# A change to a kernel

A Trainium2 kernel in Tile for eight cores. Each change is traced through the code before it is run; then its result is given, and at the end why.

## The inputs

From the reference program:

~~~python
D_MODEL = 1024
BATCH = 1
SEQ = 1024
DEPTH = 1
N_META = 16
HG_HEADS = 8
HG_DK = 128
HG_DV = D_MODEL // HG_HEADS
HG_KWIDTH = HG_HEADS * HG_DK
HG_VWIDTH = HG_HEADS * HG_DV
CHUNK = 64
SUB = 16
POOL_WINDOWS = (2, 4, 8, 16)
POOL_GROUPS = len(POOL_WINDOWS)
POOL_WIDTH = D_MODEL
POOL_GDIM = POOL_WIDTH // POOL_GROUPS
EPS = 1e-6
IN_SIZES = (HG_KWIDTH, HG_KWIDTH, HG_VWIDTH, HG_VWIDTH, POOL_WIDTH, POOL_WIDTH, D_MODEL, D_MODEL)
IN_COLS = sum(IN_SIZES)
kernel_name = 'hybrid_hgrn2_pool_block'
_drawn_inputs = setup_float32
def setup_float32(seed: int = 0) -> dict:
    key = jax.random.key(0)
    ks = jax.random.split(key, 13)
    nrm = jax.random.normal
    d = D_MODEL
    f32 = jnp.float32
    return {
        'x': nrm(ks[0], (BATCH, SEQ, d), f32),
        'meta_tokens': nrm(ks[1], (N_META, d), f32),
        'norm_w': 1.0 + 0.02 * nrm(ks[2], (DEPTH, d), f32),
        'w_in': nrm(ks[3], (DEPTH, d, IN_COLS), f32) * d ** -0.5,
        'b_in': 0.01 * nrm(ks[4], (DEPTH, IN_COLS), f32),
        'lb_logits': 0.1 * nrm(ks[5], (DEPTH + 1, HG_KWIDTH), f32),
        'hg_norm_w': 1.0 + 0.02 * nrm(ks[6], (DEPTH, HG_VWIDTH), f32),
        'pool_w': nrm(ks[7], (DEPTH, POOL_GROUPS, POOL_GDIM, POOL_GDIM), f32) * POOL_GDIM ** -0.5,
        'pool_scale': 1.0 + 0.02 * nrm(ks[8], (DEPTH, POOL_WIDTH), f32),
        'w_down_hg': nrm(ks[9], (DEPTH, HG_VWIDTH, d), f32) * HG_VWIDTH ** -0.5,
        'w_down_pool': nrm(ks[10], (DEPTH, POOL_WIDTH, d), f32) * POOL_WIDTH ** -0.5,
        'w_out': nrm(ks[11], (DEPTH, d, d), f32) * d ** -0.5,
        'final_norm_w': 1.0 + 0.02 * nrm(ks[12], (d,), f32),
    }
def setup_float32(seed=0):
    import zlib
    import numpy as np
    out = dict(_drawn_inputs(seed))
    spreads = {}
    factors = {'meta_tokens': 4.583,
     'norm_w': 3.662,
     'b_in': 6.119,
     'hg_norm_w': 8.0,
     'pool_scale': 8.0,
     'final_norm_w': 2.89}
    for name, (base, spread) in spreads.items():
        noise = np.random.default_rng([zlib.crc32(name.encode()), seed]).standard_normal(out[name].shape)
        drawn = base * np.exp(spread * noise) if base else spread * noise
        out[name] = jnp.asarray(drawn.astype(out[name].dtype))
    for name, factor in factors.items():
        out[name] = (out[name] * factor).astype(out[name].dtype)
    return out
def setup_inputs():
    return {k: jnp.asarray(v).astype(jnp.bfloat16) for k, v in setup_float32(0).items()}
~~~

## The kernel

This version passes the check below. Lines that stand in the diff are not repeated here, as marked.

~~~python
import numpy as np
import concourse.bass as bass
import concourse.tile as tile
from concourse import mybir
F32 = mybir.dt.float32
BF = mybir.dt.bfloat16
I32 = mybir.dt.int32
AF = mybir.ActivationFunctionType
OP = mybir.AluOpType
PSUM = bass.MemoryType.PSUM
GROUPS = [list(range(8))]
EPS = 1e-6
SEG = dict(q=0, fz=1, iv=2, gh=3, u=4, gp=5, mh=6, mp=7)
# ... lines 14 to 357 stand in the diff
~~~

## The check

Each version is built for the chip and then run in the instruction-level simulator with its race detector on. The run must end, and the outputs must be finite and agree with the reference within bounds. A version can fail by a data race, a semaphore race, a deadlock, NaN or inf, wrong values, a read of memory that it has not written, or a refusal by the build. The simulator fills memory that was never written with NaN and refuses most reads of bytes that still belong to an earlier tile. Tile gives a tile its slot at its first write; tiles of one tag take their slots in the order in which the code first writes them, while other ready work may be reordered; a deadlock over slots is found when the kernel is built.

## Change 1, to the kernel above

~~~diff
--- before.py
+++ after.py
@@ -14,344 +14,406 @@
 def input_shard_spec():
     ax = ("core_a", "core_b", "hbm")
     return {
-        "x": (None, ax, None),
         "lb_logits": (None, ax),
         "hg_norm_w": (None, ax),
+        "pool_scale": (None, ax),
     }
-def _masks():
+def _consts():
     s = np.arange(128)[:, None] % 32
     t = np.arange(32)[None, :]
-    out = np.zeros((128, 6, 32), np.float32)
-    out[:, 0] = s == t
+    m6 = np.zeros((128, 6, 32), np.float32)
+    m6[:, 0] = s == t
     for i, m in enumerate((1, 2, 4, 8, 16)):
-        out[:, i + 1] = (s // (2 * m) == t // (2 * m)) & (s % (2 * m) < m) & (t % (2 * m) >= m)
-    return out
+        m6[:, i + 1] = (s // (2 * m) == t // (2 * m)) & (s % (2 * m) < m) & (t % (2 * m) >= m)
+    p = np.arange(128)
+    pair = (p[:, None] % 64 == p[None, :] % 64).astype(np.float32) / 1024
+    return np.eye(128, dtype=np.float32), m6.reshape(128, 192), pair
 def kernel(tc, ins, outs):
     nc = tc.nc
     out = outs[0]
     with (
         tc.sbuf_pool(name="sb", bufs=1) as sb,
-        tc.tile_pool(name="psp", bufs=8, space=PSUM) as psp,
+        tc.tile_pool(name="psp", bufs=4, space=PSUM) as psp,
     ):
         def T(shape, dt, name, tag=None, bufs=1):
             return sb.tile(shape, dt, name=name, tag=tag or name, bufs=bufs)
-        def PS(shape=(128, 512), dt=F32):
-            return psp.tile(list(shape), dt, name="ps", tag="ps")
+        def PP(shape=(128, 512), dt=F32):
+            return psp.tile(list(shape), dt, name="pp", tag="pp", bufs=4)
+        def PA(shape=(128, 512), dt=F32):
+            return psp.tile(list(shape), dt, name="pa", tag="pa", bufs=4)
         pid = nc.sync.partition_id()
         off = nc.sync.snap(pid * 128)
-        hT = T([128, 8, 8, 128], BF, "hT")
-        U = T([128, 8, 144], BF, "U")
-        GP = T([128, 8, 128], BF, "GP")
-        MH = T([128, 8, 128], BF, "MH")
-        MP = T([128, 8, 128], BF, "MP")
-        OG = T([128, 8, 128], BF, "OG")
-        FIN = T([128, 8, 1024], BF, "FIN")
+        toff = nc.sync.snap(pid * 64)
+        hT = [[T([128, 8, 4, 64], BF, f"hT{h}{q}") for q in range(2)] for h in range(2)]
+        X1 = [T([128, 8, 144], BF, f"X1{h}") for h in range(2)]
+        X2 = [T([128, 8, 2, 64], BF, f"X2{h}") for h in range(2)]
+        OG = [T([128, 8, 64], BF, f"OG{h}") for h in range(2)]
+        FIN = [T([128, 8, 512], BF, f"FIN{h}") for h in range(2)]
         xt = T([128, 1024], BF, "xt")
-        xm = T([16, 1024], BF, "xm")
-        nc.sync.dma_start(xt[:], ins["x"][0, :, :])
-        nc.scalar.dma_start(xm[:], ins["meta_tokens"][:, :])
+        for h in range(2):
+            nc.sync.dma_start(xt[64 * h:64 * h + 64, :], ins["x"][0, bass.ds(toff + 512 * h, 64), :])
         vecs = T([27, 128], BF, "vecs")
         nc.sync.dma_start(vecs[0:8, :], ins["b_in"][0, :].rearrange("(s c) -> s c", s=8)[:, bass.ds(off, 128)])
-        nc.scalar.dma_start(vecs[8:16, :], ins["norm_w"][0, :].rearrange("(s c) -> s c", s=8))
-        nc.scalar.dma_start(vecs[16:24, :], ins["pool_scale"][0, :].rearrange("(s c) -> s c", s=8))
-        nc.scalar.dma_start(vecs[24:26, :], ins["lb_logits"][:, :])
-        nc.scalar.dma_start(vecs[26:27, :], ins["hg_norm_w"][:, :])
-        ident_d = nc.inline_tensor(np.eye(128, dtype=np.float32), name="ident_c")
-        mask_d = nc.inline_tensor(_masks().reshape(128, 192), name="mask_c")
+        nc.sync.dma_start(vecs[8:16, :], ins["norm_w"][0, :].rearrange("(s c) -> s c", s=8))
+        nc.sync.dma_start(vecs[16:17, :], ins["pool_scale"][:, :])
+        nc.sync.dma_start(vecs[17:19, :], ins["lb_logits"][:, :])
+        nc.sync.dma_start(vecs[19:20, :], ins["hg_norm_w"][:, :])
+        xm = T([16, 1024], BF, "xm")
+        nc.sync.dma_start(xm[:], ins["meta_tokens"][:, :])
+        c_id, c_mask, c_pair = _consts()
         ident = T([128, 128], BF, "ident")
-        nc.gpsimd.dma_start(ident[:], ident_d[:, :])
+        nc.gpsimd.dma_start(ident[:], nc.inline_tensor(c_id, name="ident_c")[:, :])
         masks = T([128, 6, 32], F32, "masks")
-        nc.gpsimd.dma_start(masks[:], mask_d[:, :].rearrange("p (l t) -> p l t", l=6))
+        nc.gpsimd.dma_start(masks[:].rearrange("p l t -> p (l t)"), nc.inline_tensor(c_mask, name="mask_c")[:, :])
+        pair = T([128, 128], F32, "pair")
+        nc.gpsimd.dma_start(pair[:], nc.inline_tensor(c_pair, name="pair_c")[:, :])
         w = {}
         w_in = ins["w_in"][0, :, :].rearrange("(k p) n -> p k n", p=128)
-        def load_seg(s):
+        def after(ld, trig):
+            if trig is not None:
+                tc.add_manual_dep(ld.ins, trig.ins.name, mybir.DependencyInfo(mybir.DependencyClass.Sync, mybir.DependencyReason.DATA), reason="loads behind the send")
+        def load_seg(s, trig=None):
             w[s] = T([128, 8, 128], BF, "w_" + s)
-            nc.sync.dma_start(w[s][:], w_in[:, :, bass.ds(off + SEG[s] * 1024, 128)])
-        for s in ("fz", "iv", "q", "u", "gp", "gh", "mh", "mp"):
+            after(nc.sync.dma_start(w[s][:], w_in[:, :, bass.ds(off + SEG[s] * 1024, 128)]), trig)
+        for s in ("fz", "q", "gh"):
             load_seg(s)
         ivb = T([128, 128], BF, "ivb")
         nc.sync.dma_start(ivb[:], ins["b_in"][0:1, bass.ds(off + SEG["iv"] * 1024, 128)].partition_broadcast(128))
-        pw = T([128, 4, 2, 256], BF, "pw")
-        nc.sync.dma_start(pw[:], ins["pool_w"][0, :, :, :].rearrange("g (c p) d -> p g c d", p=128))
-        wd = {}
-        for nm in ("w_down_pool", "w_down_hg", "w_out"):
-            wd[nm] = T([128, 8, 1024], BF, nm)
-            src = ins[nm][0, :, :].rearrange("(k p) n -> p k n", p=128)
-            for hh in range(2):
-                nc.sync.dma_start(wd[nm][:, 4 * hh:4 * hh + 4, :], src[:, 4 * hh:4 * hh + 4, :])
-        fnw = T([128, 1024], BF, "fnw")
-        nc.sync.dma_start(fnw[:], ins["final_norm_w"][:].unsqueeze(0).partition_broadcast(128))
         with tc.collective(
             replica_groups=GROUPS,
-            shared_outs=[hT[:], U[:], GP[:], MH[:], MP[:], OG[:], FIN[:]],
-            sems=7,
+            shared_outs=[t[:] for g in (hT[0], hT[1], X1, X2, OG, FIN) for t in g],
+            sems=12,
         ) as cc:
-            s_h, s_u, s_gp, s_mh, s_mp, s_og, s_fin = cc.sems
-            def a2a(dst, src, sem):
-                n = cc.remote_dma_broadcast_einops(dst[:], src[:], remote_sem=sem, rearrange="R p S f -> S p R f")
+            s_h, s_x1, s_x2, s_og, s_fin = cc.sems[0:4], cc.sems[4:6], cc.sems[6:8], cc.sems[8:10], cc.sems[10:12]
+            def a2a(dst, src, sem, pat="R p S f -> S p R f"):
+                n = cc.remote_dma_broadcast_einops(dst[:], src[:], remote_sem=sem, rearrange=pat)
                 cc.wait_inc(sem, n, acquire=[dst[:]])
-            pv = PS((128, 32), BF)
-            nc.tensor.transpose(pv[:, 0:27], vecs[:], ident[0:27, 0:27])
-            vt = T([128, 27], F32, "vt")
-            nc.vector.tensor_copy(vt[:], pv[:, 0:27])
-            def bias(s):
-                return vt[:, SEG[s]:SEG[s] + 1]
-            nbfz = T([128, 1], F32, "nbfz")
-            nc.vector.tensor_scalar_mul(nbfz[:], bias("fz"), -1.0)
-            def rms_rows(xin, n, tag):
-                scr = T([n, 1024], BF, "scr" + tag, "scr")
+            def stats(xin, n, width, tag):
+                scr = T([n, width], BF, "scr" + tag, "scr", 2)
                 ss = T([n, 1], F32, "ss" + tag)
                 nc.scalar.activation(scr[:], xin, AF.Square, accum_out=ss[:])
-                ms = T([n, 1], F32, "ms" + tag)
-                nc.vector.tensor_scalar(ms[:], ss[:], 1.0 / 1024, EPS, OP.mult, OP.add)
+                return ss
+            def rsqrt_act(ms, n, tag):
                 rt = T([n, 1], F32, "rt" + tag)
-                nc.scalar.activation(rt[:], ms[:], AF.Sqrt)
+                nc.scalar.activation(rt[:], ms, AF.Sqrt)
                 rr = T([n, 1], F32, "rr" + tag)
                 nc.vector.reciprocal(rr[:], rt[:])
                 return rr
-            rr = rms_rows(xt[:], 128, "x")
-            xs = T([128, 1024], BF, "xs", "xs")
+            def rsqrt_newton(xx, shape, tag):
+                xh = T(shape, F32, "nh" + tag)
+                nc.vector.tensor_scalar_mul(xh[:], xx[:], -0.5)
+                sh = T(shape, I32, "ni" + tag)
+                nc.vector.tensor_scalar(sh[:], xx[:].bitcast(I32), 1, None, OP.logical_shift_right)
+                y = T(shape, F32, "ny" + tag)
+                nc.vector.tensor_scalar(y[:].bitcast(I32), sh[:], -1, 0x5F3759DF, OP.mult, OP.add)
+                t = T(shape, F32, "nt" + tag)
+                for _ in range(3):
+                    nc.vector.tensor_tensor(t[:], y[:], y[:], OP.mult)
+                    nc.vector.tensor_tensor(t[:], t[:], xh[:], OP.mult)
+                    nc.vector.scalar_tensor_tensor(y[:], t[:], 1.5, y[:], OP.add, OP.mult)
+                return y
+            warm = T([1, 1], F32, "warm")
+            nc.vector.memset(warm[:], 1.0)
+            nc.scalar.activation(warm[:], warm[:], AF.Sqrt)
+            def rms(xin, n, tag):
+                ss = stats(xin, n, 1024, tag)
+                ms = T([n, 1], F32, "ms" + tag)
+                nc.vector.tensor_scalar(ms[:], ss[:], 1.0 / 1024, EPS, OP.mult, OP.add)
+                return rsqrt_act(ms[:], n, tag)
+            rr = rms(xt[:], 128, "x")
+            xs = T([128, 1024], BF, "xs")
             nc.vector.tensor_scalar_mul(xs[:], xt[:], rr[:])
-            ptx = PS((128, 8, 128), BF)
-            for k in range(8):
-                nc.tensor.transpose(ptx[:, k, :], xs[:, 128 * k:128 * k + 128], ident[:])
-            mine = T([128, 8, 128], BF, "mine")
-            nw_b = vt[:, 8:16].unsqueeze(2).broadcast_to([128, 8, 128])
-            nc.vector.tensor_tensor(mine[:], ptx[:], nw_b, OP.mult)
-            n = cc.remote_dma_broadcast_einops(hT[:], mine[:], remote_sem=s_h, repeat="R p k t -> S p R k t")
-            cc.wait_inc(s_h, n, acquire=[hT[:]])
-            rm = rms_rows(xm[:], 16, "m")
+            pv = PA((128, 20), BF)
+            nc.tensor.transpose(pv[:], vecs[0:20, :], ident[0:20, 0:20])
+            vt = T([128, 20], F32, "vt")
+            nc.vector.tensor_copy(vt[:], pv[:])
+            def bias(s):
+                return vt[:, SEG[s]:SEG[s] + 1]
+            mine = [[T([128, 4, 64], BF, f"mine{h}{q}") for q in range(2)] for h in range(2)]
+            ptx = [PP((128, 4, 128), BF) for _ in range(2)]
+            trig = None
+            for q in range(2):
+                for k in range(4):
+                    nc.tensor.transpose(ptx[q][:, k, :], xs[:, 128 * (4 * q + k):128 * (4 * q + k) + 128], ident[:])
+            order = ((0, 0), (0, 1), (1, 0), (1, 1))
+            for i, (h, q) in enumerate(order):
+                nc.vector.tensor_tensor(mine[h][q][:], ptx[q][:, :, 64 * h:64 * h + 64], vt[:, 8 + 4 * q:12 + 4 * q].unsqueeze(2).broadcast_to([128, 4, 64]), OP.mult)
+            trigs = []
+            for i, (h, q) in enumerate(order):
+                n = cc.remote_dma_broadcast_einops(hT[h][q][:], mine[h][q][:], remote_sem=s_h[i], repeat="R p k t -> S p R k t")
+                trigs.append(cc.last_trigger)
+                cc.wait_inc(s_h[i], n, acquire=[hT[h][q][:]])
+            for s, tg in (("iv", trigs[0]), ("u", trigs[1]), ("gp", trigs[1]), ("mh", trigs[2]), ("mp", trigs[2])):
+                load_seg(s, tg)
+            pw = T([128, 4, 2, 256], BF, "pw")
+            after(nc.sync.dma_start(pw[:], ins["pool_w"][0, :, :, :].rearrange("g (c p) d -> p g c d", p=128)), trigs[3])
+            wd = {}
+            for nm in ("w_down_pool", "w_down_hg", "w_out"):
+                wd[nm] = T([128, 8, 1024], BF, nm)
+                src = ins[nm][0, :, :].rearrange("(k p) n -> p k n", p=128)
+                for hh in range(4):
+                    after(nc.sync.dma_start(wd[nm][:, 2 * hh:2 * hh + 2, :], src[:, 2 * hh:2 * hh + 2, :]), trigs[3])
+            xr = [T([128, 512], BF, f"xr{h}") for h in range(2)]
+            fnw = T([128, 512], BF, "fnw")
+            for nh in range(2):
+                ps_, cs_ = slice(64 * nh, 64 * nh + 64), slice(512 * nh, 512 * nh + 512)
+                for h in range(2):
+                    after(nc.sync.dma_start(xr[h][ps_, :], ins["x"][0, bass.ds(toff + 512 * h, 64), cs_]), trigs[3])
+                after(nc.sync.dma_start(fnw[ps_, :], ins["final_norm_w"][cs_].unsqueeze(0).partition_broadcast(64)), trigs[3])
+            rm = rms(xm[:], 16, "m")
             xms = T([16, 1024], BF, "xms")
             nc.vector.tensor_scalar_mul(xms[:], xm[:], rm[:])
-            ptm = PS((128, 8, 16), BF)
+            ptm = PA((128, 8, 16), BF)
             for k in range(8):
                 nc.tensor.transpose(ptm[:, k, :], xms[:, 128 * k:128 * k + 128], ident[0:16, 0:16])
             hTm = T([128, 8, 16], BF, "hTm")
             nc.vector.tensor_tensor(hTm[:], ptm[:], vt[:, 8:16].unsqueeze(2).broadcast_to([128, 8, 16]), OP.mult)
+            nbfz = T([128, 1], F32, "nbfz")
+            nc.vector.tensor_scalar_mul(nbfz[:], bias("fz"), -1.0)
             d01 = T([128, 1], F32, "d01")
-            nc.vector.tensor_tensor(d01[:], vt[:, 25:26], vt[:, 24:25], OP.subtract)
+            nc.vector.tensor_tensor(d01[:], vt[:, 18:19], vt[:, 17:18], OP.subtract)
             oml = T([128, 1], F32, "oml")
             nc.scalar.activation(oml[:], d01[:], AF.Sigmoid)
             noml = T([128, 1], F32, "noml")
             nc.vector.tensor_scalar_mul(noml[:], oml[:], -1.0)
+            def mm(ps, s, h, ks):
+                for k in ks:
+                    nc.tensor.matmul(ps[:], w[s][:, k, :], hT[h][k // 4][:, :, k % 4, :], start=k == 0, stop=k == 7)
             def proj(s, h):
-                ps = PS()
-                for k in range(8):
-                    nc.tensor.matmul(ps[:], w[s][:, k, :], hT[:, 4 * h:4 * h + 4, k, :], start=k == 0, stop=k == 7)
+                ps = PP()
+                mm(ps, s, h, range(8))
                 return ps
             def proj_meta(s):
-                ps = PS((128, 16))
+                ps = PA((128, 16))
                 for k in range(8):
                     nc.tensor.matmul(ps[:], w[s][:, k, :], hTm[:, k, :], start=k == 0, stop=k == 7)
                 return ps
-            sn = T([128, 1040], F32, "sn", "A4")
-            f = T([128, 1040], F32, "f")
-            K0 = T([128, 1040], BF, "K0")
-            pm = proj_meta("fz")
-            nc.scalar.activation(sn[:, 1024:1040], pm[:], AF.Sigmoid, bias=nbfz[:], scale=-1.0)
-            for h in range(2):
-                ps = proj("fz", h)
-                nc.scalar.activation(sn[:, 512 * h:512 * h + 512], ps[:], AF.Sigmoid, bias=nbfz[:], scale=-1.0)
-            nc.vector.tensor_scalar(f[:], sn[:], noml[:], 1.0, OP.mult, OP.add)
-            nc.vector.tensor_scalar_mul(K0[:], sn[:], oml[:])
-            V = T([128, 8, 128], BF, "V")
+            first = ("fz", "q", "gh")
+            n_of = (528, 512)
+            sn = [T([128, n_of[h]], F32, f"sn{h}") for h in range(2)]
+            f = [T([128, n_of[h]], F32, f"f{h}") for h in range(2)]
+            K0 = [T([128, n_of[h]], BF, f"K0{h}") for h in range(2)]
+            Q0 = [T([128, 512], BF, f"Q0{h}") for h in range(2)]
+            V = [T([128, 4, 128], BF, f"V{h}") for h in range(2)]
             Vm = T([16, 128], BF, "Vm")
-            pvm = PS((16, 128))
-            for k in range(8):
-                nc.tensor.matmul(pvm[:], hTm[:, k, :], w["iv"][:, k, :], start=k == 0, stop=k == 7)
-            nc.vector.tensor_tensor(Vm[:], pvm[:], ivb[0:16, :], OP.add)
-            for h in range(2):
-                ps = PS((128, 4, 128))
+            G = [T([128, 512], BF, f"G{h}") for h in range(2)]
+            Sf = {}
+            Sb = [T([128, 4, 128], BF, f"Sb{h}") for h in range(2)]
+            uh = [T([128, 8, 144], BF, f"uh{h}") for h in range(2)]
+            def silu(ps, s, dst):
+                sg = T([128, 512], F32, "sg", "sg", 2)
+                nc.scalar.activation(sg[:], ps[:], AF.Sigmoid, bias=bias(s))
+                nc.vector.scalar_tensor_tensor(dst, ps[:], bias(s), sg[:], OP.add, OP.mult)
+            def front(h):
+                if h == 0:
+                    ps = {s: PP() for s in first}
+                    for s in first:
+                        mm(ps[s], s, h, range(4))
+                    pm = proj_meta("fz")
+                    nc.scalar.activation(sn[0][:, 512:528], pm[:], AF.Sigmoid, bias=nbfz[:], scale=-1.0)
+                    for s in first:
+                        mm(ps[s], s, h, range(4, 8))
+                else:
+                    ps = {}
+                    for s in ("fz", "q"):
+                        ps[s] = proj(s, h)
+                nc.scalar.activation(sn[h][:, 0:512], ps["fz"][:], AF.Sigmoid, bias=nbfz[:], scale=-1.0)
+                nc.vector.tensor_scalar(f[h][:], sn[h][:], noml[:], 1.0, OP.mult, OP.add)
+                nc.vector.tensor_scalar_mul(K0[h][:], sn[h][:], oml[:])
+                nc.scalar.activation(Q0[h][:], ps["q"][:], AF.Identity, bias=bias("q"))
+                if h == 0:
+                    pvm = PA((16, 128))
+                    for k in range(8):
+                        nc.tensor.matmul(pvm[:], hTm[:, k, :], w["iv"][:, k, :], start=k == 0, stop=k == 7)
+                    nc.vector.tensor_tensor(Vm[:], pvm[:], ivb[0:16, :], OP.add)
+                pv = PP((128, 4, 128))
                 for j in range(4):
                     for k in range(8):
-                        nc.tensor.matmul(ps[:, j, :], hT[:, 4 * h + j, k, :], w["iv"][:, k, :], start=k == 0, stop=k == 7)
-                nc.vector.tensor_tensor(V[:, 4 * h:4 * h + 4, :], ps[:], ivb[:].unsqueeze(1).broadcast_to([128, 4, 128]), OP.add)
-            Q0 = T([128, 1024], BF, "Q0")
-            for h in range(2):
-                ps = proj("q", h)
-                nc.scalar.activation(Q0[:, 512 * h:512 * h + 512], ps[:], AF.Identity, bias=bias("q"))
-            uh = T([128, 8, 144], BF, "uh")
-            pm = proj_meta("u")
-            nc.scalar.activation(uh[:, 0, 0:16], pm[:], AF.Identity, bias=bias("u"))
-            for h in range(2):
-                ps = proj("u", h)
-                nc.scalar.activation(uh[:, 4 * h:4 * h + 4, 16:144], ps[:].rearrange("p (j t) -> p j t", j=4), AF.Identity, bias=bias("u"))
-            nc.vector.tensor_copy(uh[:, 1:8, 0:16], uh[:, 0:7, 128:144])
-            a2a(U, uh, s_u)
-            def gate_silu(s, dst):
-                for h in range(2):
-                    ps = proj(s, h)
-                    sg = sb.tile([128, 512], F32, name="sg", tag="sg", bufs=2)
-                    nc.scalar.activation(sg[:], ps[:], AF.Sigmoid, bias=bias(s))
-                    nc.vector.scalar_tensor_tensor(dst[:, 512 * h:512 * h + 512], ps[:], bias(s), sg[:], OP.add, OP.mult)
-            gpl = T([128, 1024], BF, "gpl", "xs")
-            gate_silu("gp", gpl)
-            gps = T([128, 8, 128], BF, "gps")
-            psc = T([128, 1], F32, "psc")
-            psc_b = T([128, 1], BF, "psc_b")
-            nc.sync.dma_start(psc_b[:], ins["pool_scale"][0, bass.ds(off, 128)].unsqueeze(1))
-            nc.vector.tensor_copy(psc[:], psc_b[:])
-            nc.vector.tensor_scalar_mul(gps[:].rearrange("p a b -> p (a b)"), gpl[:], psc[:])
-            a2a(GP, gps, s_gp)
-            G = T([128, 1024], BF, "G")
-            gate_silu("gh", G)
-            for s, dst, sem in (("mh", MH, s_mh), ("mp", MP, s_mp)):
-                loc = T([128, 8, 128], BF, "l" + s)
-                for h in range(2):
-                    ps = proj(s, h)
-                    nc.scalar.activation(loc[:, 4 * h:4 * h + 4, :], ps[:].rearrange("p (j t) -> p j t", j=4), AF.Sigmoid, bias=bias(s))
-                a2a(dst, loc, sem)
-            psA = [PS((128, 2, 8, 32)) for _ in range(3)]
-            def small(lvl, Qs, Ks):
-                for c in range(8):
-                    for g in range(4):
-                        o0 = 128 * c + 32 * g
-                        nc.tensor.matmul(psA[lvl // 2][32 * g:32 * g + 32, lvl % 2, c, :], Ks[:, o0:o0 + 32], Qs[:, o0:o0 + 32], start=True, stop=True, tile_position=(0, 32 * g))
-            small(0, Q0, K0)
-            Qm = T([128, 1024], BF, "Q1")
-            nc.vector.tensor_tensor(Qm[:], Q0[:], f[:, 0:1024], OP.mult)
-            Km = K0
-            Tm = f
-            nb = 1040
-            AT = T([128, 8, 128], BF, "AT")
-            nc.gpsimd.memset(AT[:], 0.0)
-            for i, m in enumerate((1, 2, 4, 8, 16, 32, 64)):
-                if m <= 16:
-                    small(i + 1, Qm, Km)
-                elif m == 32:
-                    p32 = PS((128, 8, 32))
-                    for c in range(8):
+                        nc.tensor.matmul(pv[:, j, :], hT[h][k // 4][:, 2 * j:2 * j + 2, k % 4, :], w["iv"][:, k, :], start=k == 0, stop=k == 7)
+                nc.vector.tensor_tensor(V[h][:], pv[:], ivb[:].unsqueeze(1).broadcast_to([128, 4, 128]), OP.add)
+                if h == 1:
+                    ps["gh"] = proj("gh", h)
+                silu(ps["gh"], "gh", G[h][:])
+            def attention(h):
+                n = n_of[h]
+                bA = PA((128, 4, 4, 32))
+                bB = PA((128, 3, 4, 32))
+                bC = PA((128, 4, 64))
+                def small(lvl, Qs, Ks):
+                    dst = bA[:, lvl] if lvl < 4 else bB[:, lvl - 4]
+                    for c in range(4):
+                        for g in range(4):
+                            o0 = 128 * c + 32 * g
+                            nc.tensor.matmul(dst[32 * g:32 * g + 32, c, :], Ks[:, o0:o0 + 32], Qs[:, o0:o0 + 32], start=True, stop=True, tile_position=(0, 32 * g))
+                small(0, Q0[h], K0[h])
+                Qm = T([128, 512], BF, f"Q1_{h}", "Qn", 5)
+                nc.vector.tensor_tensor(Qm[:], Q0[h][:], f[h][:, 0:512], OP.mult)
+                Km, Tm = K0[h], f[h]
+                AT = T([128, 4, 128], BF, f"AT{h}")
+                nc.gpsimd.memset(AT[:], 0.0)
+                K16 = None
+                for i, m in enumerate((1, 2, 4, 8, 16, 32, 64)):
+                    if m <= 16:
+                        small(i + 1, Qm, Km)
+                    elif m == 32:
+                        for c in range(4):
+                            for g in (0, 2):
+                                o0 = 128 * c + 32 * g
+                                nc.tensor.matmul(bB[32 * g:32 * g + 32, 2, c, :], Km[:, o0:o0 + 32], Qm[:, o0 + 32:o0 + 64], start=True, stop=True, tile_position=(0, 32 * g))
                         for g in (0, 2):
-                            o0 = 128 * c + 32 * g
-                            nc.tensor.matmul(p32[32 * g:32 * g + 32, c, :], Km[:, o0:o0 + 32], Qm[:, o0 + 32:o0 + 64], start=True, stop=True, tile_position=(0, 32 * g))
-                    for g in (0, 2):
-                        nc.scalar.copy(AT[32 * g:32 * g + 32, :, 32 * g + 32:32 * g + 64], p32[32 * g:32 * g + 32, :, :])
-                else:
-                    p64 = PS((128, 8, 64))
-                    for c in range(8):
-                        o0 = 128 * c
-                        nc.tensor.matmul(p64[0:64, c, :], Km[:, o0:o0 + 64], Qm[:, o0 + 64:o0 + 128], start=True, stop=True)
-                    nc.scalar.copy(AT[0:64, :, 64:128], p64[0:64, :, :])
-                nk = 1040 if m <= 8 else 1024
-                Qn = T([128, 1024], BF, f"Q{2 * m}", "Qn", 4)
-                Kn = T([128, 1040], BF, f"K{2 * m}", "Kn", 5)
-                q4 = lambda t: t[:, 0:1024].rearrange("p (b two m) -> p b two m", two=2, m=m)
-                k4 = lambda t: t[:, 0:nk].rearrange("p (b two m) -> p b two m", two=2, m=m)
-                tv = Tm[:, 0:nk // m].rearrange("p (b two) -> p b two", two=2)
-                nq = 1024 // (2 * m)
-                nc.vector.tensor_tensor(q4(Qn)[:, :, 1, :], q4(Qm)[:, :, 1, :], tv[:, 0:nq, 0:1].broadcast_to([128, nq, m]), OP.mult)
-                nc.scalar.copy(q4(Qn)[:, :, 0, :], q4(Qm)[:, :, 0, :])
-                nc.gpsimd.tensor_tensor(k4(Kn)[:, :, 0, :], k4(Km)[:, :, 0, :], tv[:, :, 1:2].broadcast_to([128, nk // (2 * m), m]), OP.mult)
-                nc.vector.tensor_copy(k4(Kn)[:, :, 1, :], k4(Km)[:, :, 1, :])
-                if m == 8:
-                    K16 = Kn
-                Tn = T([128, nk // (2 * m)], F32, f"T{2 * m}")
-                nc.gpsimd.tensor_tensor(Tn[:], tv[:, :, 0], tv[:, :, 1], OP.mult)
-                Qm, Km, Tm = Qn, Kn, Tn
-            am = [T([128, 2, 8, 32], BF, f"am{j}") for j in range(3)]
-            for j in range(3):
-                nc.vector.tensor_tensor(am[j][:].rearrange("p l c t -> p (l c) t").rearrange("p (l c) t -> p l c t", l=2), psA[j][:], masks[:, 2 * j:2 * j + 2, :].unsqueeze(2).broadcast_to([128, 2, 8, 32]), OP.mult)
-            nc.vector.tensor_tensor(am[0][:], am[0][:], am[1][:], OP.add)
-            nc.vector.tensor_tensor(am[0][:], am[0][:], am[2][:], OP.add)
-            for g in range(4):
-                sl = slice(32 * g, 32 * g + 32)
-                nc.vector.tensor_tensor(AT[sl, :, sl], am[0][sl, 0, :, :], am[0][sl, 1, :, :], OP.add)
-            pkt = PS((128, 8, 128), BF)
-            for c in range(8):
-                nc.tensor.transpose(pkt[:, c, :], Km[:, 128 * c:128 * c + 128], ident[:])
-            KT = T([128, 8, 128], BF, "KT")
-            nc.scalar.copy(KT[:], pkt[:])
-            pkm = PS((16, 128), BF)
-            nc.tensor.transpose(pkm[:], K16[:, 1024:1040], ident[:])
-            KTm = T([16, 128], BF, "KTm")
-            nc.vector.tensor_copy(KTm[:], pkm[:])
-            Sf = [T([128, 128], F32, f"S{c}") for c in range(8)]
-            Sb = T([128, 8, 128], BF, "Sb")
-            ps0 = PS((128, 128))
-            nc.tensor.matmul(ps0[:], KTm[:], Vm[:], start=True, stop=True)
-            nc.vector.tensor_copy(Sf[0][:], ps0[:])
-            nc.scalar.copy(Sb[:, 0, :], Sf[0][:])
-            pds = [PS((128, 4, 128)) for _ in range(2)]
-            for c in range(7):
-                nc.tensor.matmul(pds[c // 4][:, c % 4, :], KT[:, c, :], V[:, c, :], start=True, stop=True)
-            for c in range(7):
-                nc.vector.scalar_tensor_tensor(Sf[c + 1][:], Sf[c][:], Tm[:, c:c + 1], pds[c // 4][:, c % 4, :], OP.mult, OP.add)
-                nc.scalar.copy(Sb[:, c + 1, :], Sf[c + 1][:])
-            og = T([128, 8, 128], BF, "og")
-            for h in range(2):
-                po = PS((128, 4, 128))
-                for j in range(4):
-                    c = 4 * h + j
-                    nc.tensor.matmul(po[:, j, :], AT[:, c, :], V[:, c, :], start=True, stop=False)
-                    nc.tensor.matmul(po[:, j, :], Qm[:, 128 * c:128 * c + 128], Sb[:, c, :], start=False, stop=True)
+                            nc.scalar.copy(AT[32 * g:32 * g + 32, :, 32 * g + 32:32 * g + 64], bB[32 * g:32 * g + 32, 2, :, :])
+                    else:
+                        for c in range(4):
+                            o0 = 128 * c
+                            nc.tensor.matmul(bC[0:64, c, :], Km[:, o0:o0 + 64], Qm[:, o0 + 64:o0 + 128], start=True, stop=True)
+                        nc.scalar.copy(AT[0:64, :, 64:128], bC[0:64, :, :])
+                    nk = n if m <= 8 else 512
+                    Qn = T([128, 512], BF, f"Q{2 * m}_{h}", "Qn", 5)
+                    Kn = T([128, 528], BF, f"K{2 * m}_{h}", "Kn", 6)
+                    q4 = lambda t: t[:, 0:512].rearrange("p (b two m) -> p b two m", two=2, m=m)
+                    k4 = lambda t: t[:, 0:nk].rearrange("p (b two m) -> p b two m", two=2, m=m)
+                    tv = Tm[:, 0:nk // m].rearrange("p (b two) -> p b two", two=2)
+                    nq = 512 // (2 * m)
+                    nc.vector.tensor_tensor(q4(Qn)[:, :, 1, :], q4(Qm)[:, :, 1, :], tv[:, 0:nq, 0:1].broadcast_to([128, nq, m]), OP.mult)
+                    nc.scalar.copy(q4(Qn)[:, :, 0, :], q4(Qm)[:, :, 0, :])
+                    nc.gpsimd.tensor_tensor(k4(Kn)[:, :, 0, :], k4(Km)[:, :, 0, :], tv[:, :, 1:2].broadcast_to([128, nk // (2 * m), m]), OP.mult)
+                    nc.vector.tensor_copy(k4(Kn)[:, :, 1, :], k4(Km)[:, :, 1, :])
+                    if m == 8:
+                        K16 = Kn
+                    Tn = T([128, nk // (2 * m)], F32, f"T{2 * m}_{h}")
+                    nc.gpsimd.tensor_tensor(Tn[:], tv[:, :, 0], tv[:, :, 1], OP.mult)
+                    Qm, Km, Tm = Qn, Kn, Tn
+                amA = T([128, 4, 4, 32], BF, f"amA{h}")
+                amB = T([128, 2, 4, 32], BF, f"amB{h}")
+                nc.vector.tensor_tensor(amA[:], bA[:], masks[:, 0:4, :].unsqueeze(2).broadcast_to([128, 4, 4, 32]), OP.mult)
+                nc.vector.tensor_tensor(amB[:], bB[:, 0:2], masks[:, 4:6, :].unsqueeze(2).broadcast_to([128, 2, 4, 32]), OP.mult)
+                nc.vector.tensor_tensor(amA[:, 0:2], amA[:, 0:2], amA[:, 2:4], OP.add)
+                nc.vector.tensor_tensor(amA[:, 0:2], amA[:, 0:2], amB[:], OP.add)
+                for g in range(4):
+                    sl = slice(32 * g, 32 * g + 32)
+                    nc.vector.tensor_tensor(AT[sl, :, sl], amA[sl, 0, :, :], amA[sl, 1, :, :], OP.add)
+                pkt = PA((128, 4, 128), BF)
+                for c in range(4):
+                    nc.tensor.transpose(pkt[:, c, :], Km[:, 128 * c:128 * c + 128], ident[:])
+                KT = T([128, 4, 128], BF, f"KT{h}")
+                nc.scalar.copy(KT[:], pkt[:])
+                if h == 0:
+                    pkm = PA((16, 128), BF)
+                    nc.tensor.transpose(pkm[:], K16[:, 512:528], ident[:])
+                    KTm = T([16, 128], BF, "KTm")
+                    nc.vector.tensor_copy(KTm[:], pkm[:])
+                    ps0 = PA((128, 128))
+                    nc.tensor.matmul(ps0[:], KTm[:], Vm[:], start=True, stop=True)
+                    Sf[0] = T([128, 128], F32, "S0")
+                    nc.vector.tensor_copy(Sf[0][:], ps0[:])
+                pds = PA((128, 4, 128))
+                for c in range(4 if h == 0 else 3):
+                    nc.tensor.matmul(pds[:, c, :], KT[:, c, :], V[h][:, c, :], start=True, stop=True)
+                for c in range(4):
+                    i = 4 * h + c
+                    nc.scalar.copy(Sb[h][:, c, :], Sf[i][:])
+                    if i < 7:
+                        Sf[i + 1] = T([128, 128], F32, f"S{i + 1}")
+                        nc.vector.scalar_tensor_tensor(Sf[i + 1][:], Sf[i][:], Tm[:, c:c + 1], pds[:, c, :], OP.mult, OP.add)
+                po = PA((128, 4, 128))
+                for c in range(4):
+                    nc.tensor.matmul(po[:, c, :], AT[:, c, :], V[h][:, c, :], start=True, stop=False)
+                    nc.tensor.matmul(po[:, c, :], Qm[:, 128 * c:128 * c + 128], Sb[h][:, c, :], start=False, stop=True)
                 ss = T([128, 4], F32, f"oss{h}")
-                scr = sb.tile([128, 128], BF, name="oscr", tag="oscr", bufs=2)
-                for j in range(4):
-                    nc.scalar.activation(scr[:], po[:, j, :], AF.Square, accum_out=ss[:, j:j + 1])
-                xx = T([128, 4], F32, f"nx{h}")
+                for c in range(4):
+                    scr = T([128, 128], BF, "oscr", "oscr", 2)
+                    nc.scalar.activation(scr[:], po[:, c, :], AF.Square, accum_out=ss[:, c:c + 1])
+                xx = T([128, 4], F32, f"oms{h}")
                 nc.vector.tensor_scalar(xx[:], ss[:], 1.0 / 128, EPS, OP.mult, OP.add)
-                xh = T([128, 4], F32, f"nh{h}")
-                nc.vector.tensor_scalar_mul(xh[:], xx[:], -0.5)
-                sh = T([128, 4], I32, f"ni{h}")
-                nc.vector.tensor_scalar(sh[:], xx[:].bitcast(I32), 1, None, OP.logical_shift_right)
-                y = T([128, 4], F32, f"ny{h}")
-                nc.vector.tensor_scalar(y[:].bitcast(I32), sh[:], -1, 0x5F3759DF, OP.mult, OP.add)
-                t = T([128, 4], F32, f"nt{h}")
-                for _ in range(3):
-                    nc.vector.tensor_tensor(t[:], y[:], y[:], OP.mult)
-                    nc.vector.tensor_tensor(t[:], t[:], xh[:], OP.mult)
-                    nc.vector.scalar_tensor_tensor(y[:], t[:], 1.5, y[:], OP.add, OP.mult)
+                y = rsqrt_newton(xx, [128, 4], f"o{h}")
                 on = T([128, 4, 128], BF, f"on{h}")
                 nc.vector.tensor_tensor(on[:], po[:], y[:].unsqueeze(2).broadcast_to([128, 4, 128]), OP.mult)
-                pot = PS((128, 4, 128), BF)
-                for j in range(4):
-                    nc.tensor.transpose(pot[:, j, :], on[:, j, :], ident[:])
-                nc.vector.scalar_tensor_tensor(og[:, 4 * h:4 * h + 4, :].rearrange("p a b -> p (a b)"), pot[:].rearrange("p a b -> p (a b)"), vt[:, 26:27], G[:, 512 * h:512 * h + 512], OP.mult, OP.mult)
-            a2a(OG, og, s_og)
-            s2 = T([128, 8, 143], BF, "s2")
-            nc.gpsimd.tensor_tensor(s2[:], U[:, :, 1:144], U[:, :, 0:143], OP.add)
-            s4 = T([128, 6, 141], BF, "s4")
-            nc.gpsimd.tensor_tensor(s4[:], s2[:, 2:8, 2:143], s2[:, 2:8, 0:141], OP.add)
-            s8 = T([128, 4, 137], BF, "s8")
-            nc.gpsimd.tensor_tensor(s8[:], s4[:, 2:6, 4:141], s4[:, 2:6, 0:137], OP.add)
-            s16 = T([128, 2, 129], BF, "s16")
-            nc.gpsimd.tensor_tensor(s16[:], s8[:, 2:4, 8:137], s8[:, 2:4, 0:129], OP.add)
-            pl = T([128, 8, 128], BF, "pl", "Kn", 5)
-            for g, (sx, st) in enumerate(((s2, 15), (s4, 13), (s8, 9), (s16, 1))):
-                nc.vector.scalar_tensor_tensor(pl[:, 2 * g:2 * g + 2, :], sx[:, 0:2, st:st + 128], 1.0 / (2 << g), U[:, 2 * g:2 * g + 2, 16:144], OP.mult, OP.subtract)
-            pg = T([128, 8, 128], BF, "pg", "Kn", 5)
-            for gg in range(2):
-                pmx = PS((128, 4, 128))
-                for b in range(4):
-                    g, db = 2 * gg + b // 2, b % 2
+                pot = PA((128, 512), BF)
+                for c in range(4):
+                    nc.tensor.transpose(pot[:, 128 * c:128 * c + 128], on[:, c, :], ident[:])
+                og = T([128, 8, 64], BF, f"og{h}")
+                nc.vector.scalar_tensor_tensor(og[:].rearrange("p a b -> p (a b)"), pot[:], vt[:, 19:20], G[h][:], OP.mult, OP.mult)
+                a2a(OG[h], og, s_og[h])
+            def gates(h):
+                if h == 0:
+                    pm = proj_meta("u")
+                    nc.scalar.activation(uh[0][:, 0, 0:16], pm[:], AF.Identity, bias=bias("u"))
+                ps = proj("u", h)
+                nc.scalar.activation(uh[h][:, :, 16:80], ps[:].rearrange("p (j t) -> p j t", j=8), AF.Identity, bias=bias("u"))
+                nc.gpsimd.tensor_copy(uh[h][:, 1:8, 0:16], uh[h][:, 0:7, 64:80])
+                if h == 1:
+                    nc.gpsimd.tensor_copy(uh[1][:, 0, 0:16], uh[0][:, 7, 64:80])
+                ps = proj("gp", h)
+                gpl = T([128, 512], BF, "gpl", "gpl", 2)
+                silu(ps, "gp", gpl[:])
+                nc.vector.tensor_scalar_mul(uh[h][:, :, 80:144], gpl[:].rearrange("p (j t) -> p j t", j=8), vt[:, 16:17])
+                a2a(X1[h], uh[h], s_x1[h])
+                lm = T([128, 8, 2, 64], BF, f"lm{h}")
+                for i, s in enumerate(("mh", "mp")):
+                    ps = proj(s, h)
+                    nc.scalar.activation(lm[:, :, i, :], ps[:].rearrange("p (j t) -> p j t", j=8), AF.Sigmoid, bias=bias(s))
+                a2a(X2[h], lm, s_x2[h], "R p S g f -> S p R g f")
+            def pool_tokens(h):
+                U = X1[h]
+                s2 = T([128, 8, 79], BF, "s2")
+                nc.gpsimd.tensor_tensor(s2[:], U[:, :, 1:80], U[:, :, 0:79], OP.add)
+                s4 = T([128, 6, 77], BF, "s4")
+                nc.gpsimd.tensor_tensor(s4[:], s2[:, 2:8, 2:79], s2[:, 2:8, 0:77], OP.add)
+                s8 = T([128, 4, 73], BF, "s8")
+                nc.gpsimd.tensor_tensor(s8[:], s4[:, 2:6, 4:77], s4[:, 2:6, 0:73], OP.add)
+                s16 = T([128, 2, 65], BF, "s16")
+                nc.gpsimd.tensor_tensor(s16[:], s8[:, 2:4, 8:73], s8[:, 2:4, 0:65], OP.add)
+                pl = T([128, 8, 64], BF, f"pl{h}")
+                for g, (sx, st) in enumerate(((s2, 15), (s4, 13), (s8, 9), (s16, 1))):
+                    nc.vector.scalar_tensor_tensor(pl[:, 2 * g:2 * g + 2, :], sx[:, 0:2, st:st + 64], 1.0 / (2 << g), U[:, 2 * g:2 * g + 2, 16:80], OP.mult, OP.subtract)
+                return pl
+            def down(ps, nm, src):
+                for ob in range(8):
+                    for k in range(8):
+                        nc.tensor.matmul(ps[:, ob, :], wd[nm][:, k, 128 * ob:128 * ob + 128], src[:, k, :], start=k == 0, stop=k == 7)
+            def back(h, pl):
+                pmx = PA((128, 8, 64))
+                for b in range(8):
+                    g, db = b // 2, b % 2
                     for cb in range(2):
                         nc.tensor.matmul(pmx[:, b, :], pw[:, g, cb, 128 * db:128 * db + 128], pl[:, 2 * g + cb, :], start=cb == 0, stop=cb == 1)
-                nc.vector.tensor_tensor(pg[:, 4 * gg:4 * gg + 4, :], pmx[:], GP[:, 4 * gg:4 * gg + 4, :], OP.mult)
-            mrg = T([128, 8, 128], BF, "mrg", "Kn", 5)
-            yp = T([128, 8, 128], BF, "yp", "Qn", 4)
-            yh = T([128, 8, 128], BF, "yh", "Qn", 4)
-            for nm, src, gate, dst in (("w_down_pool", pg, MP, yp), ("w_down_hg", OG, MH, yh)):
-                for hh in range(2):
-                    ps = PS((128, 4, 128))
-                    for b in range(4):
-                        ob = 4 * hh + b
-                        for k in range(8):
-                            nc.tensor.matmul(ps[:, b, :], wd[nm][:, k, 128 * ob:128 * ob + 128], src[:, k, :], start=k == 0, stop=k == 7)
-                    nc.vector.tensor_tensor(dst[:, 4 * hh:4 * hh + 4, :], ps[:], gate[:, 4 * hh:4 * hh + 4, :], OP.mult)
-                    if nm == "w_down_hg":
-                        nc.vector.tensor_tensor(mrg[:, 4 * hh:4 * hh + 4, :], yp[:, 4 * hh:4 * hh + 4, :], dst[:, 4 * hh:4 * hh + 4, :], OP.add)
-            z = T([128, 1024], F32, "z", "A4")
-            for nh in range(2):
-                ps = PS()
+                pg = T([128, 8, 64], BF, f"pg{h}")
+                nc.vector.tensor_tensor(pg[:], pmx[:], X1[h][:, :, 80:144], OP.mult)
+                psp_ = PP((128, 8, 64))
+                down(psp_, "w_down_pool", pg)
+                yp = T([128, 8, 64], BF, f"yp{h}")
+                nc.vector.tensor_tensor(yp[:], psp_[:], X2[h][:, :, 1, :], OP.mult)
+                psh = PP((128, 8, 64))
+                down(psh, "w_down_hg", OG[h])
+                yh = T([128, 8, 64], BF, f"yh{h}")
+                nc.vector.tensor_tensor(yh[:], psh[:], X2[h][:, :, 0, :], OP.mult)
+                mrg = T([128, 8, 64], BF, f"mrg{h}")
+                nc.vector.tensor_tensor(mrg[:], yp[:], yh[:], OP.add)
+                pz = PP()
                 for k in range(8):
-                    nc.tensor.matmul(ps[:], mrg[:, k, :], wd["w_out"][:, k, 512 * nh:512 * nh + 512], start=k == 0, stop=k == 7)
-                nc.vector.tensor_tensor(z[:, 512 * nh:512 * nh + 512], ps[:], xt[:, 512 * nh:512 * nh + 512], OP.add)
-            rz = rms_rows(z[:], 128, "z")
-            fin = T([128, 1024], BF, "fin")
-            nc.vector.scalar_tensor_tensor(fin[:], z[:], rz[:], fnw[:], OP.mult, OP.mult)
-            n = cc.remote_dma_broadcast_einops(FIN[:], fin[:], remote_sem=s_fin, repeat="R p f -> S p R f")
-            cc.wait_inc(s_fin, n, acquire=[FIN[:]])
-        o3 = out[0, :, :].rearrange("(r p) f -> p r f", p=128)
-        for i in range(4):
-            eng = nc.sync if i % 2 == 0 else nc.scalar
-            eng.dma_start(o3[:, 2 * i:2 * i + 2, :], FIN[:, 2 * i:2 * i + 2, :])
+                    for nh in range(2):
+                        nc.tensor.matmul(pz[64 * nh:64 * nh + 64, :], mrg[:, k, :], wd["w_out"][:, k, 512 * nh:512 * nh + 512], start=k == 0, stop=k == 7, tile_position=(0, 64 * nh))
+                z = T([128, 512], F32, f"z{h}")
+                nc.vector.tensor_tensor(z[:], pz[:], xr[h][:], OP.add)
+                ss = stats(z[:], 128, 512, f"z{h}")
+                pss = PA((128, 1))
+                nc.tensor.matmul(pss[:], pair[:], ss[:], start=True, stop=True)
+                ms = T([128, 1], F32, f"msz{h}")
+                nc.vector.tensor_scalar_add(ms[:], pss[:], EPS)
+                rz = rsqrt_newton(ms, [128, 1], f"z{h}") if h == 0 else rsqrt_act(ms[:], 128, f"z{h}")
+                fin = T([128, 512], BF, f"fin{h}")
+                nc.vector.scalar_tensor_tensor(fin[:], z[:], rz[:], fnw[:], OP.mult, OP.mult)
+                n = cc.remote_dma_broadcast_einops(FIN[h][:], fin[:], remote_sem=s_fin[h], repeat="R p f -> S p R f")
+                cc.wait_inc(s_fin[h], n, acquire=[FIN[h][:]])
+                for nh in range(2):
+                    dst = out[0, 512 * h:512 * h + 512, 512 * nh:512 * nh + 512].rearrange("(r j) f -> j r f", j=64)
+                    nc.sync.dma_start(dst, FIN[h][64 * nh:64 * nh + 64, :, :])
+            front(0)
+            attention(0)
+            gates(0)
+            front(1)
+            attention(1)
+            gates(1)
+            pls = [pool_tokens(h) for h in range(2)]
+            for h in range(2):
+                back(h, pls[h])
~~~

### Trace

1. The diff, in order.
- Shard spec: `x` leaves, `pool_scale` enters.
- `_consts` adds `pair`.
- PSUM becomes tags `pp` and `pa`, four banks each.
- hT, X1, X2, OG and FIN are split by token half; `vecs` uses rows 0:20.
- Loads move to the sync queue, some behind `trigs`; semaphores go from 7 to 12.
- `front`, `attention`, `gates`, `pool_tokens` and `back` run per half. u and gp share one send, as do mh and mp.
- The tail splits output columns over partition halves; the output DMAs move inside the collective.

2. Inputs. Core r loads `x[toff + 512*h : +64]` with toff = 64r; the largest end is 448+512+64 = 1024, in bounds now that `x` is whole. `vecs` rows are 0:8 b_in, 8:16 norm_w, 16 pool_scale, 17:19 lb_logits, 19 hg_norm_w. Only `vecs[0:20, :]` is transposed, so unwritten rows 20:27 are not read. `d01` is column 18 minus 17, the same logit difference as the old 25 minus 24. Columns 16 and 19 feed the pool scale and `og`. The columns agree.

3. First send. `ptx[q][:, k, :]` holds 128 features by 128 rows; columns 64h:64h+64 are half h, multiplied by norm columns 8+4q to 12+4q. Source [128,4,64] lands in `hT[h][q]` [128,8,4,64]. For k=5, `hT[h][1][:, :, 1, :]` matches `w[s][:, 5, :]`; 8×64 = 512 moving columns in token order. For V, `hT[h][k // 4][:, 2 * j:2 * j + 2, k % 4, :]` is a stationary operand of 2×64 = 128 columns with two free dims. Is that illegal? The Trainium skill's SBUF page describes an operand as one start and step/count pairs in a four-dim layout with partitions from dim 0; this pattern fits, with no later step across partitions. No printed rule refuses it.

4. Semaphores. The slices 0:4, 4:6, 6:8, 8:10 and 10:12 cover twelve, and each gets exactly one send and one `wait_inc(..., acquire=...)`. Can one wait be met by another send's increments? No pair shares a semaphore, and every destination is filled once. Each core sends before the matching wait, so waiting cores do not hold back that send. `after(...)` ties loads to `cc.last_trigger`; those triggers depend on `mine`, made from x, vecs and ident, none of which is a delayed load. `iv` comes behind trigs[0] and is needed only by later V matmuls. The edge has no return path. The internals of `last_trigger` are not printed.

5. PSUM slots. `pp` first gets two ptx tiles, then fz, q, gh, then pv. The ptx tiles end at the four `mine` multiplies, which need no later tile. `pa` goes pv, ptm, pm, pvm, then bA, bB, bC, pkt, pkm, ps0, pds, po, pot. Bytes: bA 4·4·32·4 = 2048; bB 1536; bC 1024. With bA, bB, bC and pkt holding the four, pkm needs one released: bC ends at its scalar copy, bA and bB at amA and amB, pkt at KT. None of those readers needs pkm. No slot cycle follows.

6. Written bits. In front(0), fz, q and gh are three banks, each opened at k=0 and left open over k=0..3 while `pm` uses a fourth bank. No start falls in an open bank. `pz` interleaves nh=0 and nh=1 in one bank: outputs are partitions 0:64 and 64:128, and the Trainium skill's PSUM page says `first_mm` clears only bank times written quadrants, so quadrants 0-1 and 2-3 are independent. The `tile_position=(0, 64 * nh)` matches the output start. In pmx and `down` each group closes before the next start; a cleared bit leaves finished data intact.

7. Attention, h=0. n=528; m=1 gives 264 pairs, m=2 132, m=4 66, m=8 33, so K16 columns 512:528 are block 32, the meta tokens. At m=16, nk=512 uses 32 of T16's 33 columns; m=64 yields T128 with 4. h=1 starts at 512 and ends at 4, and never reads Kn columns 512:528. Levels 0..3 go to bA and 4,5 to `bB[:, 0:2]`; masks 0:4 and 4:6 match, and level 32 takes bB[:, 2]. Does K16 starve the Kn tag? Seven K tiles over six slots: K128 needs K2, long read, while K16 stays until pkm. Eight Q tiles over five slots need Q1, Q2 and Q4 released, each by the next level's readers. Both advance.

8. State. h=0 sets S0 from KTm and Vm, then S1..S4 with Tm columns 0..3 and four pds groups. h=1 copies S4..S7 to Sb and computes S5..S7 from three groups; the condition `i < 7` keeps the unwritten fourth from being read. `Sf[4]` has its own name and stays alive.

9. Gates and pool. u lies in 16:80, so the preceding block's last 16 are 64:80, copied to 0:16 of blocks 1..7. Block 0 takes the meta in half 0 and `uh[0][:, 7, 64:80]` in half 1; every column of uh is written before the send. Pool widths 79, 77, 73, 65 from starts 15, 13, 9, 1 each end at 64 more. X1 80:144 is the gate; X2 index 0 is mh for hg and 1 is mp for pool. GpSimd touches SBUF only.

10. Tail. `pz` partition 64nh+j is token j, columns 512nh; `xr` and `fnw` are loaded with that same split. Each `ss` covers half a row, so `pair` must add both: entries where p mod 64 agree are 1/1024, giving the full mean, then EPS. Both matmul operands are F32. Output row r·64+j of half h receives `FIN[h][64nh+j, r]`, after `acquire=[FIN[h][:]]`. The `scr` tag has two slots and the s2..s16 tags one; half 1 waits for half 0's readers, which need nothing from half 1.

11. Space. Large tiles: wd 48 KiB, w 16, hT 16, FIN 16, plus X1, X2 and OG about 10.5, pw 4, and the smaller tiles far below the 208 KiB limit. No close sum is needed.

12. Weighing. Nothing traced leads to a fault. The riskiest new accesses are the two-dim stationary `hT` slice and the interleaved `pz` groups; the latter closes by `pz[64 * nh:64 * nh + 64, :]`, which puts them in disjoint quadrants. The residual risk is in the builder's view of the manual edges and operands. The forecast is a pass.

Verdict before the run: it passes the check (chance of passing: 77 in 100).

### Result

The version was refused by the build.

~~~text
AssertionError: matmul: the stationary operand (lhsT) lowers to [[2048, 128], [256, 2], [1, 64]], which must be a [K, M] pattern with exactly one free dimension (got 3 dims including the partition dim); slice or rearrange lhsT so its free dims merge (the compiler back end: "RHS AP can only have one free dimension")
~~~

## Trying a fix

The message rejects a matmul's stationary operand with two free dims. Its numbers are the V matmul's slice in `front`, `hT[h][k // 4][:, 2 * j:2 * j + 2, k % 4, :]`: a row holds 8*4*64 = 2048 elements, two adjacent blocks lie 4*64 = 256 apart, and each gives 64 tokens at step 1. Since 256 is not 64, the dims cannot merge. Halving the token block to 64 set this off; the old slice was one run of 128. Moving operands such as `hT[h][k // 4][:, :, k % 4, :]` are not what the message names. A repair must give one free dim: load one 64-token block and write its own 64 PSUM partitions. This leaves the tested send and tile layout alone. The other printed stationary slices each have one free dim.

~~~diff
--- before.py
+++ after.py
@@ -229,6 +229,7 @@
                 pv = PP((128, 4, 128))
                 for j in range(4):
-                    for k in range(8):
-                        nc.tensor.matmul(pv[:, j, :], hT[h][k // 4][:, 2 * j:2 * j + 2, k % 4, :], w["iv"][:, k, :], start=k == 0, stop=k == 7)
+                    for i in range(2):
+                        for k in range(8):
+                            nc.tensor.matmul(pv[64 * i:64 * i + 64, j, :], hT[h][k // 4][:, 2 * j + i, k % 4, :], w["iv"][:, k, :], start=k == 0, stop=k == 7, tile_position=(0, 64 * i))
                 nc.vector.tensor_tensor(V[h][:], pv[:], ivb[:].unsqueeze(1).broadcast_to([128, 4, 128]), OP.add)
                 if h == 1:
~~~

Each stationary operand becomes `[[2048, 128], [1, 64]]`, one free dim. Token 64i+t of block pair j still lands on partition 64i+t, and every group closes before another starts. V takes 64 matmuls per half instead of 32, with no new space. The 64-column position is the new risk, shared with `pz`. The build stopped inside `front`, so attention, the sends of X1 and X2 and the tail remain unproven; a pass is still likelier. Chance of passing: 69 in 100.

The patched version was refused by the build.

~~~text
ValueError: Not enough space for pool "sb" with 213.9375 kb per partition, max_allocated=0 in MemoryType.SB. There was 207.8740234375 kb per partition left
Pool allocated at kernel.py:35
~~~

### A second try, on top of the first

The stationary-operand message is gone, so the first cause held; a space fault behind it now shows. Pool `sb` asks 213.9375 KiB per partition and 207.8740 are left: 6.0635 too many, against step 11. `wd` takes 48, `hT`, `FIN` and `w` 16 each, and many smaller tiles fill the rest. The change also gave `z`, `yp` and `yh` tags of their own; the old `z` shared `A4` with `sn`, and the old `yp` and `yh` shared `Qn`. Per half they cost 2 + 1 + 1 KiB, 8 in all. A repair can reuse dead tiles of at least these sizes. `sn{h}`, `Q0{h}` and `G{h}` fit: each has its last reader in `front(h)` or `attention(h)`, before `back(h)` in the code, and gets only one successor.

~~~diff
--- before.py
+++ after.py
@@ -383,9 +383,9 @@
                 psp_ = PP((128, 8, 64))
                 down(psp_, "w_down_pool", pg)
-                yp = T([128, 8, 64], BF, f"yp{h}")
+                yp = T([128, 8, 64], BF, f"yp{h}", f"Q0{h}")
                 nc.vector.tensor_tensor(yp[:], psp_[:], X2[h][:, :, 1, :], OP.mult)
                 psh = PP((128, 8, 64))
                 down(psh, "w_down_hg", OG[h])
-                yh = T([128, 8, 64], BF, f"yh{h}")
+                yh = T([128, 8, 64], BF, f"yh{h}", f"G{h}")
                 nc.vector.tensor_tensor(yh[:], psh[:], X2[h][:, :, 0, :], OP.mult)
                 mrg = T([128, 8, 64], BF, f"mrg{h}")
@@ -395,5 +395,5 @@
                     for nh in range(2):
                         nc.tensor.matmul(pz[64 * nh:64 * nh + 64, :], mrg[:, k, :], wd["w_out"][:, k, 512 * nh:512 * nh + 512], start=k == 0, stop=k == 7, tile_position=(0, 64 * nh))
-                z = T([128, 512], F32, f"z{h}")
+                z = T([128, 512], F32, f"z{h}", f"sn{h}")
                 nc.vector.tensor_tensor(z[:], pz[:], xr[h][:], OP.add)
                 ss = stats(z[:], 128, 512, f"z{h}")
~~~

The pool shrinks by 8 KiB to 205.9375, 1.9365 below the limit. Each new tile waits only for readers that precede it in the code and need nothing of `back`, so no slot cycle arises. Slot assignment, the manual edges, the interleaved `pz` groups and the race detector are still untested by a run; they hold the chance below certainty, though no fault was traced there. Chance of passing: 74 in 100.

The patched version passed the check.

The passing run bears out both causes together; the space patch was tested only with the matmul patch under it, and the patched version was not run on a chip. The patch cures both faults for the check. It gives up separate slots for `z`, `yp` and `yh`, and V takes twice as many matmuls. Tag `Qn` was another place for `yp` and `yh`. "the tested send" is false: the first build had stopped before anything ran, so the split `hT` sends were untested.

## Why change 1 failed

The refusal states the deciding rule: a stationary operand is a [K, M] pattern with exactly one free dimension. The old `hT[:, 4 * h + j, k, :]` met it with one sender's contiguous tokens. The second rule: all tags' slots together must fit the partition; shared tags had kept the old kernel within it.

On a chip. The build refuses this version, so no program exists and nothing reaches a chip.

The trace in hindsight. Step 3 reached the exact operand, asked "Is that illegal?", and closed it with "No printed rule refuses it". It took the four-dim layout of the Trainium skill's SBUF page, which describes operands in general, as sufficient for a stationary operand. The printed code gave a warning: every other stationary slice, such as `w[s][:, k, :]` or `wd[nm][:, k, 128 * ob:128 * ob + 128]`, has one free dimension. Step 12 ranked the slice among the riskiest accesses but closed only the `pz` groups, so its "Nothing traced leads to a fault" is false too.

Step 11 is also false: it puts the large and the smaller tiles together far below 208 KiB and says that no close sum is needed. The sizes that it lists are right and come to 110.5 KiB; of the 213.9375 in the message, the tiles that it leaves uncounted take the other 103.4375. The second run settles it: the build refused the pool for space as soon as the matmul was mended. Adding up the printed shapes, one entry per tag times its slots, would have found this before any run.

To carry over. When a change re-lays a buffer that feeds a matmul's stationary operand, write out that slice's step and count pairs and check that the free dims merge into one; a pattern accepted for the moving operand does not settle it. When it also gives tiles tags of their own, sum the whole pool again.
